# A change to a kernel

A Trainium2 kernel in raw Bass. Each change is traced through the code before it is run; then its result is given, and at the end why.

## The inputs

From the reference program:

~~~python
D_MODEL = 2048
BATCH = 1
SEQ = 256
DEPTH = 1
D_MIX = D_MODEL
D_SSM = D_MIX // 2
D_ATTN = D_MIX - D_SSM
HEAD_DIM = 64
N_HEADS = D_ATTN // HEAD_DIM
SSM_GROUP = 16
N_SSM_GROUPS = D_SSM // SSM_GROUP
SSM_STATE = 64
DILATIONS = ((128, 1), (512, 4), (2048, 16))
D_FF = ((8 * D_MODEL // 3 + 127) // 128) * 128
DT_MIN = 0.001
DT_MAX = 0.1
EPS = 1e-6
NEG_INF = -1e30
_first_inputs = first_inputs
_narrow_inputs = first_inputs
GRID_W = 64
CTX_LEN = 256
NH_A = 8
DK_A = 128
DV_A = 256
QK_A = NH_A * DK_A
V_A = NH_A * DV_A
CONV_W = 3
CHUNK = 64
M_INIT = -1e30
NH_B = 16
NKV_B = 4
HD_B = 128
Q_B = NH_B * HD_B
KV_B = NKV_B * HD_B
ROT_HALF = HD_B // 2
ROPE_THETA = 10000.0
Q_BLOCK = 128
ALPHA = (2 * DEPTH) ** 0.25
BETA = (8 * DEPTH) ** -0.25
KV_WIDTHS = (2 * QK_A, V_A, 4 * NH_A, KV_B, KV_B)
N_KV = 2 * QK_A + V_A + 4 * NH_A + 2 * KV_B
OUT_WIDTHS = (V_A, V_A, Q_B, Q_B, 2 * D_MODEL)
N_IN = N_KV + 2 * V_A + 2 * Q_B + 2 * D_MODEL
_drawn_inputs = setup_inputs
def setup_inputs(seed=0):
    out = dict(first_inputs(seed))
    for name, value in second_inputs(seed + 1).items():
        if name != "x":
            out[name + "_2"] = value
    return out
def setup_inputs(seed=0):
    import zlib
    import numpy as np
    out = dict(_drawn_inputs(seed))
    spreads = {}
    factors = {}
    for name, (base, spread) in spreads.items():
        noise = np.random.default_rng([zlib.crc32(name.encode()), seed]).standard_normal(out[name].shape)
        drawn = base * np.exp(spread * noise) if base else spread * noise
        out[name] = __import__('jax').numpy.asarray(drawn.astype(out[name].dtype))
    for name, factor in factors.items():
        out[name] = (out[name] * factor).astype(out[name].dtype)
    return out
~~~

## The kernel

This version passes the check below. Parts that the changes do not touch are left out, as marked.

~~~python
from contextlib import ExitStack
import numpy as np
import concourse.bass as bass
from concourse import mybir
F32 = mybir.dt.float32
F32R = mybir.dt.float32r
ALU = mybir.AluOpType
ACT = mybir.ActivationFunctionType
X_AXIS = mybir.AxisListType.X
P = 128
SEQ = 256
D = 2048
KT = D // P
D_FF = 5504
FT = D_FF // P
BLK = 512
HALF = D // 2
# ... lines 18 to 22 left out
EPS = 1e-6
SLOTS = 4
LEAD = 4
# ... lines 26 to 29 left out
NH_B, NKV_B, HD_B = 16, 4, 128
GRID_W = 64
ALPHA = 2.0 ** 0.25
GATE0 = 2 * NH_A * DK_A + NH_A * DV_A
KB0 = GATE0 + 4 * NH_A
JOBS = [("ffn1", None, None), ("w_u", 8, 2), ("w_qkv", 8, 6), ("glu", 4, 2), ("w_out", 8, 4), ("ffn2", None, None),
# ... lines 36 to 40 left out
def plan():
    chunk, pair, where = 0, 0, {}
    for name, nch, nb in JOBS:
# ... lines 44 to 48 left out
AT = plan()
TOTAL_CHUNKS = AT["end"][0]
class Steps:
    def __init__(self, eng, sem):
        self.eng, self.sem, self.n = eng, sem, 0
    def did(self, ins):
        self.n += 1
        ins.then_inc(self.sem, 1)
        return self.n
    def settle(self):
        self.eng.wait_ge(self.sem, self.n)
def build(nc, A, out):
    ctx = ExitStack()
    with ctx:
        def sem(name):
            return ctx.enter_context(nc.semaphore(name))
        top = [16512]
        def at(name, shape, dt=F32, offset=None):
            size = 4 * int(np.prod(shape[1:]))
            if offset is None:
                offset = top[0]
                top[0] += -(-size // 32) * 32
            assert offset + size <= 229344, (name, offset, size)
            return nc.alloc_sbuf_tensor_at(name, shape, dt, offset=offset)
# ... lines 73 to 79 left out
        resid = at("resid", [P, 2, D])
# ... lines 81 to 86 left out
        w_raw = at("w_raw", [P, SLOTS, 2 * BLK])
        w_hi = at("w_hi", [P, SLOTS, 2 * BLK], F32R)
        w_lo = at("w_lo", [P, SLOTS, 2 * BLK], F32R)
# ... lines 90 to 95 left out
        row_stats = at("row_stats", [P, 2, 4, 6])
        token_norm = at("token_norm", [P, 16])
        row_mv = token_norm[:, 0:4].rearrange("p (h v) -> p h v", h=2)
        norm_mean, norm_root, rstd, row_sq = (token_norm[:, 4 + 2 * n:6 + 2 * n] for n in range(4))
# ... lines 100 to 104 left out
        stage0 = top[0]
        r = Region(stage0)
# ... lines 107 to 110 left out
        ctx_nat = at("ctx_nat", [P, D], offset=r.o - 4 * 4 * BLK)
        ctx_tmp = at("ctx_tmp", [P, 4, P], offset=stage0_dscale)
        cx_stats = at("cx_stats", [P, 4, 6], offset=stage0_dscale)
        fin_row = at("fin_row", [P, D], offset=r.o - 4 * 4 * BLK)
        top_ffn = r.o
        acc = ctx.enter_context(nc.psum_tensor("acc", [P, 2, 2, BLK], F32))
        pst = ctx.enter_context(nc.psum_tensor("pst", [P, 4, BLK], F32))
        w_raw_ready = [sem(f"w_raw_ready{s}") for s in range(SLOTS)]
        w_hi_done, w_lo_done, w_used = sem("w_hi_done"), sem("w_lo_done"), sem("w_used")
        fetched = [sem("fetched_a"), sem("fetched_b")]
        consts_ready = sem("consts_ready")
        x_ready = [sem(f"x_ready{q}") for q in range(4)]
        tt_turned, tt_hi, tt_lo, pst_evac = sem("tt_turned"), sem("tt_hi"), sem("tt_lo"), sem("pst_evac")
        cn_mean, cn_root, cn_rstd = sem("cn_mean"), sem("cn_root"), sem("cn_rstd")
        dve_steps = sem("dve_steps")
        nt_square, nt_mean, nt_root, nt_diag = sem("nt_square"), sem("nt_mean"), sem("nt_root"), sem("nt_diag")
        nt_turned, nt_hi, nt_lo = sem("nt_turned"), sem("nt_hi"), sem("nt_lo")
        g_turned, g_hi_done, g_lo_done = sem("g_turned"), sem("g_hi_done"), sem("g_lo_done")
        c_loaded, c_silu = sem("c_loaded"), sem("c_silu")
        mod_ready = [sem("mod_ready0"), sem("mod_ready1")]
        mod_used, mod_copied, mod_picked, mod_added, mod_done = (
            sem("mod_" + n) for n in ("used", "copied", "picked", "added", "done"))
# ... lines 133 to 139 stand in the diff
            c = s if c is None else c
            if not isinstance(c, int) or c >= SLOTS:
# ... lines 142 to 161 stand in the diff
                c = None if i is None else i * k + s
                if eng is nc_act:
                    round_chunk(eng, s, c, None if i is None else i * (k // SLOTS) + s // SLOTS)
                else:
                    rest_chunk(eng, s, c)
        nc_act, nc_dve = nc.scalar, nc.vector
        def block_product(pe, s0, c0, hi, lo, par, nch, pair, between=None, turning=None, n=BLK, halves=False, first_k=0):
            pe.wait_ge(fetched[par], pair + 1)
            for j in range(nch):
                if turning is not None:
                    turning.before_chunk(j)
                pe.wait_ge(w_lo_done, c0 + j + 1)
                slot = (s0 + j) % SLOTS
                for kk in range(2):
                    k = 2 * j + kk
                    wh = w_hi[:, slot, kk * n:(kk + 1) * n]
                    wl = w_lo[:, slot, kk * n:(kk + 1) * n]
                    for h in range(2):
                        kx = (k + first_k) % (2 * nch)
                        xh, xl = hi[:, kx, h * P:(h + 1) * P], lo[:, kx, h * P:(h + 1) * P]
                        o = acc[:, par, h, 0:n]
                        pe.matmul(o, xh, wh, start=k == 0, stop=False)
                        pe.matmul(o, xh, wl, start=False, stop=False)
                        mm = pe.matmul(o, xl, wh, start=False, stop=k == 2 * nch - 1)
                    if halves and kk == 0:
                        between()
# ... lines 188 to 193 stand in the diff
        dscale_of["att"] = dscale_att
        def plan_turn(name, n, normed):
            turns[name] = (turn_count[0], turn_count[1], n, normed)
            turn_count[0] += n
            turn_count[1] += int(normed)
        for name, n, normed in (("att", 8, True), ("ssm", 8, True),
                                ("ha", 16, False), ("ob", 16, False), ("merge", 16, False)):
            plan_turn(name, n, normed)
        def norm_squares_act(act, src, junk):
            for h in range(2):
                act.activation(junk[:, h, :], src[:, h, :], ACT.Square,
                               accum_out=stat[:, h:h + 1]).then_inc(nt_square, 1)
        def norm_root_act(act, name):
            act.wait_ge(nt_mean, turns[name][1] + 1)
            act.activation(stat[:, 4:6], stat[:, 2:4], ACT.Sqrt).then_inc(nt_root, 1)
# ... lines 209 to 211 left out
        def norm_mean_dve(dve, name, width=D):
            dve.wait_ge(nt_square, 2 * (turns[name][1] + 1))
            dve.tensor_scalar(stat[:, 2:4], stat[:, 0:2], 1.0 / width, EPS, ALU.mult, ALU.add).then_inc(nt_mean, 1)
        def norm_diag_dve(dve, name):
            dve.wait_ge(nt_root, turns[name][1] + 1)
            steps.did(dve.reciprocal(stat[:, 6:8], stat[:, 4:6]))
# ... lines 218 to 221 left out
        def norm_dve(dve, name, width=D):
            norm_mean_dve(dve, name, width)
            norm_diag_dve(dve, name)
        def turn_act(act, name, gain=None, dst=0, bias=None, tiles=None):
            t0, _, n, _ = turns[name]
            for k in tiles or range(n):
                act.wait_ge(nt_turned, t0 + k + 1)
                o, i = operands(name)[0][:, dst + k, :], pst[:, (t0 + k) % 4, 0:SEQ]
                if bias is not None:
                    ins = act.activation(o, i, ACT.Identity, scale=gain[:, k:k + 1], bias=bias[:, k:k + 1])
                elif gain is not None:
                    ins = act.activation(o, i, ACT.Copy, scale=gain[:, k:k + 1])
                else:
                    ins = act.activation(o, i, ACT.Copy)
                ins.then_inc(nt_hi, 1)
        def turn_dve(dve, name, gain=None, dst=0, bias=None, tmp=None, tiles=None):
            t0, _, n, _ = turns[name]
            for k in tiles or range(n):
                dve.wait_ge(nt_hi, t0 + k + 1)
                o, i = operands(name)[1][:, dst + k, :], pst[:, (t0 + k) % 4, 0:SEQ]
                hi = operands(name)[0][:, dst + k, :].bitcast(F32)
# ... lines 243 to 354 left out
        def rows_mean_dve(dve, use):
# ... lines 356 to 361 left out
            dve.scalar_tensor_tensor(out=norm_mean, in0=row_mv[:, :, 1], scalar=EPS, in1=row_sq,
                                     op0=ALU.add, op1=ALU.add).then_inc(cn_mean, 1)
        def rows_root_act(act, use):
            act.wait_ge(cn_mean, use + 1)
            act.activation(norm_root, norm_mean, ACT.Sqrt).then_inc(cn_root, 1)
        def rows_rstd_dve(dve, use):
            dve.wait_ge(cn_root, use + 1)
            dve.reciprocal(rstd, norm_root).then_inc(cn_rstd, 1)
        class RowsFirst:
            def __init__(self, pe, use, loaded=None, ahead=0):
                self.pe, self.use, self.loaded, self.ahead = pe, use, loaded, ahead
            def before_chunk(self, j):
                for p in range(2 * j, 2 * j + 2) if j < 2 else (4, 5) if j == 2 else (6, 7) if j == 4 else ():
# ... lines 375 to 378 left out
                    if self.ahead and p % 2 == 0:
                        self.pe.wait_ge(fetched[1 - p // 2 % 2], AT["ffn2"][1] + 1)
# ... lines 381 to 384 left out
        class RowsAhead:
            def __init__(self, pe):
                self.pe, self.n = pe, 0
            def __call__(self):
                p = self.n - 26
                self.n += 1
                if 0 <= p < LEAD:
                    self.pe.wait_ge(fetched[1 - p // 2], AT["w_out"][1] + 2)
# ... lines 393 to 440 left out
        NB = 11
        LAST = D_FF - (NB - 1) * BLK
# ... lines 443 to 473 left out
        def mod_copy_act(act, blk):
            act.wait_ge(mod_used, blk * 8 + 8)
            act.activation(mod_nat[:], pst[:, 2, 0:SEQ], ACT.Copy).then_inc(mod_copied, 1)
# ... lines 477 to 500 left out
        def ffn_sp(sp, name, w_gate, w_up, w_down, between=None):
# ... lines 502 to 518 left out
        def hi_tiles(act, n_use, b):
            act.wait_ge(g_turned, b + (NB * n_use + 1))
            act.activation(g_hi[:, tiles_of(b), :], turned_tiles[:, 0:width(b) // P, :], ACT.Copy).then_inc(g_hi_done, 1)
        def lo_tiles(dve, n_use, b):
            dve.wait_ge(g_hi_done, b + (NB * n_use + 1))
            dve.tensor_tensor(g_lo[:, tiles_of(b), :], turned_tiles[:, 0:width(b) // P, :],
                              g_hi[:, tiles_of(b), :].bitcast(F32), ALU.subtract).then_inc(g_lo_done, 1)
        def turn_gated(pe, n_use, b, p):
            pe.wait_ge(fetched[1], p + 2)
# ... lines 528 to 533 left out
        def ffn_act(act, name, n_use):
            def it(b, s, c, p, i, blk):
# ... lines 536 to 543 left out
                act.wait_ge(w_used, c + 8)
                act.wait_ge(fetched[1], p + 1)
                for h in range(2):
                    ins = act.activation(silu_gate[:, h, 0:n], acc[:, 0, h, 0:n], ACT.Silu, scale=rstd[:, h:h + 1])
                ins.then_inc(fetched[0], 1)
# ... lines 549 to 560 left out
        def ffn_dve(dve, name, n_use, loaded=None):
            b0 = NB * n_use
            def it(b, s, c, p, i, blk):
# ... lines 564 to 572 left out
                dve.wait_ge(w_used, c + 16)
                dve.wait_ge(fetched[0], p + 2)
# ... lines 575 to 579 left out
                ins.then_inc(fetched[1], 1)
# ... lines 581 to 604 left out
        def down_evacuated(eng, q, p, n_use):
            if q % 2:
                eng.wait_ge(pst_evac, 2 * n_use + (q + 1) // 2)
            else:
                eng.wait_ge(fetched[q // 2], p + NB + 2)
# ... lines 610 to 613 left out
        def cx_turn_pe(pe, h, g, p0):
# ... lines 615 to 617 left out
            if n == 0:
                pe.wait_ge(fetched[0], p0 + NB + 2)
# ... lines 620 to 627 left out
        def cx_step_act(act, q, j):
            if (q, j) in CX_ROOT:
                act.wait_ge(cn_mean, CX_ROOT.index((q, j)) + 4)
                act.activation(norm_root[:, 0:1], norm_mean[:, 0:1], ACT.Sqrt).then_inc(cn_root, 1)
# ... lines 632 to 640 left out
        def cx_step_dve(dve, q, j):
            if q and j == LEAD + 1:
                dve.wait_ge(*((pst_evac, 2 + q // 2) if q % 2 == 0 else (fetched[q // 2], AT["ffn2"][1] + NB + 2)))
                rows_stats_dve(dve, q - 1)
            if (q, j) in CX_STATS:
# ... lines 646 to 651 left out
                dve.tensor_scalar(norm_mean[:, 0:1], row_mv[:, 0, 1:2], EPS, None, ALU.add).then_inc(cn_mean, 1)
            if (q, j) in CX_NORM:
                dve.wait_ge(cn_root, CX_NORM.index((q, j)) + 4)
                steps.did(dve.reciprocal(rstd[:, 0:1], norm_root[:, 0:1]))
                steps.settle()
                dve.tensor_scalar(ctx_nat[:], ctx_nat[:], row_mv[:, 0, 0:1], rstd[:, 0:1],
                                  ALU.subtract, ALU.mult).then_inc(cx_ready, 1)
            for h, g in cx_evacuations(q, j):
# ... lines 660 to 665 left out
                dve.tensor_tensor(act_lo[:, 4 * g:4 * g + 4, h * P:(h + 1) * P], ctx_tmp[:],
                                  act_hi[:, 4 * g:4 * g + 4, h * P:(h + 1) * P].bitcast(F32), ALU.subtract).then_inc(cx_lo, 1)
                dve.wait_ge(cx_lo, 4 * h + g + 1)
        def down_pe(pe, name, n_use, chained):
# ... lines 670 to 672 left out
            for q in range(4):
                if q % 2 == 0:
                    pe.wait_ge(fetched[q // 2], p0 + NB + 1)
                for j in range(DOWN_CHUNKS):
# ... lines 677 to 694 left out
                    pe.wait_ge(w_lo_done, s1 + DOWN_CHUNKS * q + j + 1)
                    slot = (s1 + DOWN_CHUNKS * q + j) % SLOTS
                    for k in range(2 * j, min(2 * j + 2, FT)):
                        wh = w_hi[:, slot, (k % 2) * BLK:(k % 2 + 1) * BLK]
                        wl = w_lo[:, slot, (k % 2) * BLK:(k % 2 + 1) * BLK]
# ... lines 700 to 705 left out
                    mm.then_inc(w_used, 1)
# ... lines 707 to 721 left out
        def down_dve(dve, name, n_use, chained):
            s0, p0 = AT[name]
            s1 = s0 + 16 * NB
            if chained:
                mod_scale_dve(dve)
                dve.wait_ge(sp_ready, 2)
                dve.reciprocal(pr(T1), pr(DEN)).then_inc(sp_recip, 1)
            for q in range(4):
                for j in range(LEAD, DOWN_CHUNKS + LEAD):
# ... lines 731 to 735 left out
                    elif q:
                        if j in (TURN_AT + LEAD, TURN_AT + LEAD + 1):
                            rows_lo_dve(dve, 1, 2 * q - 2 + j - TURN_AT - LEAD)
                        elif j == TURN_AT + LEAD + 2:
# ... lines 740 to 742 left out
                dve.wait_ge(w_used, s1 + DOWN_CHUNKS * (q + 1))
                o = resid[:, :, q * BLK:(q + 1) * BLK]
                ins = dve.scalar_tensor_tensor(out=o, in0=down_banks[q], scalar=0.5, in1=o,
                                               op0=ALU.mult, op1=ALU.add)
                ins.then_inc(pst_evac if q % 2 else fetched[q // 2], 1)
                if chained:
                    dve.wait_ge(*((pst_evac, (q + 1) // 2) if q % 2 else (fetched[q // 2], p0 + NB + 2)))
        def job(name):
            nch, nb = next((n, b) for j, n, b in JOBS if j == name)
            return AT[name] + (nch, nb)
        def pairs(eng, name, body, unrolled=False, peeled=0):
            s0, p0, nch, nb = job(name)
            if nb == 2 or unrolled or name == JOBS[-1][0]:
                for i in range(nb // 2):
                    s = s0 + 2 * nch * i
                    body(i, s, s, p0 + i)
            else:
                for i in range(peeled):
                    body(i, s0 + 2 * nch * i, s0 + 2 * nch * i, p0 + i)
                with eng.Fori(peeled, nb // 2) as i:
                    body(i, s0, i * (2 * nch) + s0, i + p0)
        def stream_sp(sp, name, w, col0, first_k=0):
            nch = job(name)[2]
            def body(i, s, c, p):
                for m in range(2):
                    for j in range(nch):
                        load_chunk(sp, s + nch * m + j, cols(w, (2 * j + first_k) % (2 * nch), (i * 2 + m) * BLK + col0),
                                   c + nch * m + j)
            pairs(sp, name, body, unrolled=bool(first_k))
        def stream_pe(pe, name, between=None, turning=None, halves=False, operand=None, flip=0, first_k=0):
            nch = job(name)[2]
# ... lines 774 to 779 stand in the diff
        def stream_split(eng, name, fetch=None, between=None, unrolled=False, after=None, late=None):
            nch = job(name)[2]
            waiting = []
            def fetch_waiting():
                for c, args in waiting:
                    eng.wait_ge(w_used, c)
                    fetch(*args)
                del waiting[:]
            def body(i, s, c, p):
                for m in range(2):
                    if late is not None:
                        for j in range(nch):
                            between()
                            if j == late:
                                fetch_waiting()
                            split_ahead(eng, s + nch * m, 2 * nch, None, nch, j + LEAD, j + LEAD + 1)
                        waiting.append((c + nch * (m + 1), (m, i * 2 + m, p)))
                        continue
                    if after is not None:
                        for j in range(nch):
                            split_ahead(eng, s + nch * m, 2 * nch, None, nch, j + LEAD, j + LEAD + 1)
                            after(eng, nch * m + j + LEAD)
                    elif between is None:
                        split_ahead(eng, s + nch * m, 2 * nch, None if isinstance(i, int) else i, nch)
                    else:
# ... lines 805 to 811 stand in the diff
            fetch_waiting()
        def spread(step, eng, steps, *names, skip=0, parts=1, early=None, tail=0):
            chunks = sum(job(name)[2] * job(name)[3] for name in names) * parts - skip - tail
            state = [-skip, 0]
            def between():
                if early is not None:
                    early(eng, state[0] + skip)
                state[0] += 1
                while state[1] < min(state[0] * steps // chunks, steps):
                    step(eng, state[1])
                    state[1] += 1
            return between
        r = Region(stage0)
        prj = r("prj", [P, 2, 3 * HALF])
        q_nat, k_nat, v_nat = (prj[:, :, n * HALF:(n + 1) * HALF] for n in range(3))
        att = q_nat
        turn_tmp = at("turn_tmp", [P, ST, FRAME // 2], offset=stage0 + 4 * 4 * HALF)
        u_t = r("u_t", [P, 8, SEQ])
        glu_in = at("glu_in", [P, 2, HALF], offset=r.o - 4 * 2 * HALF)
# ... lines 831 to 834 left out
        u_nat = at("u_nat", [P, 2, HALF], offset=r.o)
# ... lines 836 to 838 left out
        bs_re, bs_im = (at(n, [P, ST, 32], offset=stage0 + 4 * 2 * FT * SEQ + 4 * ST * 32 * k)
                        for k, n in enumerate(("bs_re", "bs_im")))
        cl_re0, cl_im0 = (at(n, [P, ST, 32], offset=16512 + 4 * 2 * D + 4 * KT * SEQ * k + 4 * 12 * SEQ)
                          for k, n in enumerate(("cl_re0", "cl_im0")))
        b_re0, b_im0 = (at(n, [P, 8, P], offset=16512 + 4 * 2 * D + 4 * KT * SEQ * k + 4 * 8 * SEQ)
                        for k, n in enumerate(("b_re0", "b_im0")))
# ... lines 845 to 848 left out
        mod_ring = [[at(f"mod_ring{u}{v}", [P, 2 * BLK], offset=o) for v, o in enumerate(offsets)]
                    for u, offsets in enumerate(((r.o, r.o + 4 * 2 * BLK), (top_ffn, mod_ring_top)))]
# ... lines 851 to 871 left out
        at_scores, at_max, at_probs, at_turned, at_copied, at_out, at_fetched = (
            sem("at_" + n) for n in ("scores", "max", "probs", "turned", "copied", "out", "fetched"))
# ... lines 874 to 878 left out
        def fetch_prj(act, dst):
            def fetch(m, blk, p):
# ... lines 881 to 883 left out
                ins.then_inc(fetched[m], 1)
# ... lines 885 to 887 left out
        def turn_qku_pe(pe, first, last, after):
            for m in range(2):
                pe.wait_ge(fetched[m], AT[after][1] + 1)
# ... lines 891 to 899 left out
        def turn_qku_fetch(eng, par, first, last, copy):
            for n, (dst, src, col, t) in enumerate(TQ):
                if n % 2 == par and first <= n < last:
# ... lines 903 to 907 left out
                    copy(o, i).then_inc(tq_fetched[par], 1)
# ... lines 909 to 913 left out
        def attention1_step_pe(pe, s):
            if s == 0:
                for par in range(2):
                    pe.wait_ge(y_stored[par], 2)
# ... lines 918 to 944 left out
        def attention1_step_act(act, s):
# ... lines 946 to 956 left out
            if 0 <= n < N_HEADS1:
# ... lines 958 to 960 left out
                act.activation(probs_t[:, n % 2, :], pst[:, 2 + n % 2, 0:3 * P], ACT.Copy).then_inc(at_copied, 1)
# ... lines 962 to 998 left out
        def ssm_params_pool(pool, steps):
            M, A_, S = ALU.mult, ALU.add, ALU.subtract
# ... lines 1001 to 1038 left out
            pool.tensor_tensor(pr(DEN), pr(DEN), pr(T1), A_).then_inc(sp_ready, 1)
# ... lines 1040 to 1113 left out
        def state_b_turn_pe(pe, part, p0):
            if part:
                pe.wait_ge(bs_stored, 2)
            else:
                pe.wait_ge(fetched[1], p0 + NB + 1)
# ... lines 1119 to 1122 left out
        def state_b_store_act(act, part):
            act.wait_ge(bs_turned, part + 1)
            for v in range(2):
                act.activation((bs_re, bs_im)[part][:, 16 * v:16 * v + 16, :],
                               acc[:, 1, v, :].rearrange("p (t o) -> p t o", t=16), ACT.Copy).then_inc(bs_stored, 1)
# ... lines 1128 to 1152 left out
        def lam_c_copy_act(act):
            act.wait_ge(lam_c, 1)
            act.wait_ge(w_used, AT["w_u"][0])
            act.activation(cl_re[:], cl_re0[:], ACT.Copy).then_inc(lam_c_done, 1)
            act.activation(cl_im[:], cl_im0[:], ACT.Copy).then_inc(lam_c_done, 1)
# ... lines 1158 to 1168 left out
        def lam_b_store_act(act, half):
            act.wait_ge(lam_b_turned, half + 1)
            for part, b in enumerate((lb_re, lb_im)):
                act.activation(b[:, 4 * half:4 * half + 4, :], pst[:, 2 + part, :].rearrange("p (c s) -> p c s", c=4),
                               ACT.Copy).then_inc(lam_b_stored, 1)
        def ssm_tables_pool(pool, steps):
            M, A_, S = ALU.mult, ALU.add, ALU.subtract
# ... lines 1176 to 1232 left out
        def ssm_half_pe(pe, n):
            i = n // 2
            if n == 0:
                for par in range(2):
                    pe.wait_ge(tq_fetched[par], 2)
# ... lines 1238 to 1267 left out
        def ssm_step_dve(dve, i):
            M, A_, S = ALU.mult, ALU.add, ALU.subtract
# ... lines 1270 to 1294 left out
        def ssm_steps_pool(pool, steps):
            M, A_, S = ALU.mult, ALU.add, ALU.subtract
# ... lines 1297 to 1312 left out
        def y_hi_act(act, n):
            act.activation(act_hi[:, 2 * n:2 * n + 2, :], u_t[:, 2 * n:2 * n + 2, :], ACT.Copy).then_inc(y_hi, 1)
        def y_lo_dve(dve, n):
            dve.wait_ge(y_hi, n + 1)
            dve.tensor_tensor(act_lo[:, 2 * n:2 * n + 2, :], u_t[:, 2 * n:2 * n + 2, :],
                              act_hi[:, 2 * n:2 * n + 2, :].bitcast(F32), ALU.subtract).then_inc(y_lo, 1)
        def y_turn_pe(pe):
            for par in range(2):
                pe.wait_ge(tq_fetched[par], 6)
# ... lines 1322 to 1327 left out
        def y_store(eng, par, copy):
            for h in range(2):
                eng.wait_ge(y_turned, 2 * par + h + 1)
                copy(ssm_y[:, h, par * BLK:(par + 1) * BLK], pst[:, 2 * par + h, :]).then_inc(y_stored[par], 1)
        def glu_pe(pe):
            s0, p0 = AT["glu"]
            for m in range(2):
                pe.wait_ge(fetched[m], p0 + 1)
            for m in range(2):
                if m:
                    pe.wait_ge(fetched[1], p0 + 2)
                for j in range(4):
                    if m == 0:
                        pe.wait_ge(y_lo, j + 1)
                    pe.wait_ge(w_lo_done, s0 + 4 * m + j + 1)
                    slot = (s0 + 4 * m + j) % SLOTS
                    for kk in range(2):
                        k = 2 * j + kk
                        wh, wl = w_hi[:, slot, kk * BLK:(kk + 1) * BLK], w_lo[:, slot, kk * BLK:(kk + 1) * BLK]
                        for h in range(2):
                            xh, xl = act_hi[:, k, h * P:(h + 1) * P], act_lo[:, k, h * P:(h + 1) * P]
# ... lines 1349 to 1352 left out
                    mm.then_inc(w_used, 1)
# ... lines 1354 to 1366 left out
        def glu_dve(dve):
            s0 = AT["glu"][0]
            for j in range(8):
                for s in range(ATT1_FIRST[j], ATT1_FIRST[j + 1]):
                    attention1_step_dve(dve, s)
                    if s == ATT1_FIRST[3]:
                        dve.wait_ge(w_used, s0 + 4)
# ... lines 1374 to 1381 left out
            dve.wait_ge(w_used, s0 + 8)
            glu_bias_dve(dve, 1)
        def glu_bias_dve(dve, m):
            dve.wait_ge(row_ready, 16)
            cs = slice(m * BLK, (m + 1) * BLK)
            dve.tensor_tensor(glu_in[:, :, cs], acc[:, 0, :, :],
                              row_bglu[:, cs].unsqueeze(1).broadcast_to([P, 2, BLK]), ALU.add).then_inc(fetched[1 - m], 1)
        def glu_sigmoid_act(act, m):
            act.wait_ge(fetched[1 - m], AT["w_out"][1] + 1)
            o = glu_in[:, :, m * BLK:(m + 1) * BLK]
            act.activation(o, o, ACT.Sigmoid).then_inc(glu_sig, 1)
        def glu_product_dve(dve, m):
            dve.wait_ge(glu_sig, m + 1)
            for par in range(2):
                dve.wait_ge(y_stored[par], 2)
# ... lines 1397 to 1404 left out
        def fetch_residual(dve):
            def fetch(m, blk, p):
# ... lines 1407 to 1410 left out
                dve.tensor_tensor(o, acc[:, 1 - m, :, :], o, ALU.add).then_inc(fetched[1 - m], 1)
# ... lines 1412 to 1435 left out
        area3 = r.o
        ha = r("ha", [P, 2, D])
# ... lines 1438 to 1441 left out
        ck_nat, ckb_nat, conv_acc_c = r("ck_nat", [P, 2, HALF]), r("ckb_nat", [P, 2, BLK]), r("conv_acc_c", [P, 4, SEQ])
        assert r.o <= area2
        cen, qk_nat = at("cen", [P, 2, D], offset=stage0), at("qk_nat", [P, 2, D], offset=area3)
        ux_t = at("ux_t", [P, KT, SEQ], offset=area3)
# ... lines 1446 to 1460 left out
        den = stat[:, 60:64].rearrange("p (a b) -> p a b", a=2)
        qb_nat, sg_a = at("qb_nat", [P, 2, D], offset=area1), at("sg_a", [P, 2, D], offset=area1)
        qb_t, sg_b = at("qb_t", [P, NH_B, SEQ], offset=area2), at("sg_b", [P, 2, D], offset=area2)
        ob = at("ob", [P, 2, D], offset=area4)
        r = Region(area5 + 4 * 2 * NKV_B * HD_B)
        rope_tmp = r("rope_tmp", [P, NH_B, 2, 32])
        hn = r("hn", [P, 3, 2 * NH_B])
        row2 = r("row2", [P, 3, 2 * NH_B])
        hn_keys = r("hn_keys", [P, 3, 2 * NKV_B])
        assert r.o <= top2
        probs2 = at("probs2", [P, 2, BLK], offset=area5)
# ... lines 1472 to 1477 stand in the diff
        gate_row, diag_g, ones_full = r("gate_row", [P, D]), r("diag_g", [P, 4, P]), r("ones_full", [P, P])
        assert r.o <= top2
        b2_consts, fin_loaded, mask_loaded, ln_loaded = (
            sem(n) for n in ("b2_consts", "fin_loaded", "mask_loaded", "ln_loaded"))
        ux_ready, ux_turned, ux_stored, ux_hi, ux_lo = (sem("ux_" + n) for n in ("ready", "turned", "stored", "hi", "lo"))
        gt_sel = sem("gt_sel")
        gt_prod, gt_pre, gt_ln, gt_rows, gt_exp_in, gt_exp, gt_w, gt_cols, gt_done = (
            sem("gt_" + n) for n in ("prod", "pre", "ln", "rows", "exp_in", "exp", "w", "cols", "done"))
        cv_turned, cv_acc, cv_silu = sem("cv_turned"), sem("cv_acc"), sem("cv_silu")
        ones_set = sem("ones_set")
        ks_turned, ks_scaled, ks_prod, ks_done = (sem("ks_" + n) for n in ("turned", "scaled", "prod", "done"))
# ... lines 1489 to 1495 left out
        a2_scores, a2_max, a2_probs, a2_turned, a2_out, a2_fetched = (
            sem("a2_" + n) for n in ("scores", "max", "probs", "turned", "out", "fetched"))
        a2_copied = sem("a2_copied")
        gr_diag, gr_row, gr_done = sem("gr_diag"), sem("gr_row"), sem("gr_done")
        end_done = sem("end_done")
        hr_sq, hr_ms, hr_root = (sem("hr_" + n) for n in ("sq", "ms", "root"))
        M_, A_, S_ = ALU.mult, ALU.add, ALU.subtract
        CK_STEPS = 8
        def ck_step_act(act, s):
            if s in (1, 5):
                act.wait_ge(cn_mean, 6 + s // 4)
                act.activation(norm_root, norm_mean, ACT.Sqrt).then_inc(cn_root, 1)
        def ck_step_dve(dve, s):
# ... lines 1509 to 1512 left out
            elif s == 2:
                dve.wait_ge(cn_root, 6)
                steps.did(dve.reciprocal(rstd, norm_root))
# ... lines 1516 to 1524 left out
            if s == 4:
# ... lines 1526 to 1529 left out
                dve.tensor_scalar(norm_mean, row_mv[:, :, 1], EPS, None, A_).then_inc(cn_mean, 1)
            elif s == 6:
                dve.wait_ge(cn_root, 7)
                steps.did(dve.reciprocal(rstd, norm_root))
                steps.settle()
            if s in (6, 7):
                h = s - 6
                dve.tensor_scalar(cen[:, h, :], resid[:, h, :], row_mv[:, h, 0:1], rstd[:, h:h + 1], S_, M_).then_inc(ux_ready, 1)
# ... lines 1538 to 1570 left out
        def ux_hi_act(act, p):
            if p < UX_PAIRS:
                act.activation(act_hi[:, 2 * p:2 * p + 2, :], ux_t[:, 2 * p:2 * p + 2, :], ACT.Copy).then_inc(ux_hi, 1)
        def ux_lo_dve(dve, p):
            if p < UX_PAIRS:
                dve.wait_ge(ux_hi, p + 1)
                dve.tensor_tensor(act_lo[:, 2 * p:2 * p + 2, :], ux_t[:, 2 * p:2 * p + 2, :],
                                  act_hi[:, 2 * p:2 * p + 2, :].bitcast(F32), S_).then_inc(ux_lo, 1)
# ... lines 1579 to 1628 left out
        def gates_dve_pre(dve, n_use):
            dve.wait_ge(gt_prod, 4 * (n_use + 1))
            dve.tensor_scalar(gate_pre[0:GP, :], pst[0:GP, 0, 0:SEQ], b_if_col[0:GP, :], None, A_).then_inc(gt_pre, 1)
# ... lines 1632 to 1680 left out
        CONVS = ((NH_A, conv_acc_c, 2), (0, conv_acc_x, 4))
# ... lines 1682 to 1691 left out
        def conv_step_dve(dve, use, g):
            w0, conv_acc, _ = CONVS[use]
# ... lines 1694 to 1788 left out
        def xv_step_pe(pe, s):
            if s == 0:
                pe.wait_ge(gt_pre, 2)
                for m in range(2):
                    pe.wait_ge(fetched[m], AT["x_v"][1] + 1)
# ... lines 1794 to 1917 left out
        def mlstm_step_dve(dve, half):
# ... lines 1919 to 1924 left out
            if s < NU:
# ... lines 1926 to 1928 left out
                dve.tensor_tensor(decay[:, s % 2, :, :], neg_mask[:, s % 2, :, :],
                                  m_bc[:, s % 2, 0:SEQ].unsqueeze(1).broadcast_to([P, 2, SEQ]), S_).then_inc(ml_mask, 1)
            if 1 <= s <= NU:
# ... lines 1932 to 1937 left out
                dve.scalar_tensor_tensor(out=o, in0=pst[:, 0, :].rearrange("p (a t) -> p a t", a=2),
                                         scalar=DK_A ** -0.5, in1=o, op0=M_, op1=M_).then_inc(ml_ws, 1)
        def head_norm_act(act):
            act.wait_ge(hr_ms, 1)
            act.activation(stat[:, 36:52], stat[:, 36:52], ACT.Sqrt).then_inc(hr_root, 1)
        def head_norm_dve(dve):
            dve.wait_ge(hr_sq, 2 * NH_A)
            dve.tensor_scalar(stat[:, 36:52], stat[:, 20:36], 1.0 / DV_A, EPS, M_, A_).then_inc(hr_ms, 1)
# ... lines 1946 to 1948 left out
        def gated_act(act, func, base):
            def fetch(m, blk, p):
                act.activation(acc[:, m, :, :], acc[:, m, :, :], func).then_inc(gate_ready, 1)
            return fetch
        def gated_dve(dve, dst, base, kind=None):
            def fetch(m, blk, p):
# ... lines 1955 to 1967 left out
                ins.then_inc(fetched[m], 1)
# ... lines 1969 to 1973 left out
        def qk_root_act(act, use, h):
            n, hs = qk_norm(use)[2], qk_norm(use)[4]
            act.wait_ge(hn_ms, 2 * use + h + 1)
            act.activation(hs[:, 1, h * n:(h + 1) * n], hs[:, 0, h * n:(h + 1) * n], ACT.Sqrt).then_inc(hn_root, 1)
# ... lines 1978 to 1980 left out
        def q_stored(eng, g):
            for m in range(2):
                eng.wait_ge(fetched[m], AT["x_q"][1] + 2 + g)
# ... lines 1984 to 1992 left out
        def q_root_act(act, g):
            act.wait_ge(hn_ms, 5 + g)
            act.activation(q_stat(1, g), q_stat(0, g), ACT.Sqrt).then_inc(hn_root, 1)
        def q_mean_dve(dve, g):
            dve.wait_ge(hn_sq, 2 * QH * (g + 1))
            dve.tensor_scalar(q_stat(0, g), q_stat(0, g), 1.0 / HD_B, EPS, M_, A_).then_inc(hn_ms, 1)
        def q_scale_dve(dve, g, h):
# ... lines 2000 to 2005 left out
            dve.tensor_tensor(x, x, q_stat(2, g)[:, h, :].unsqueeze(2).broadcast_to([P, QH, HD_B]), M_).then_inc(q_scaled, 1)
        def q_gain_pool(pool, g, h):
            pool.wait_ge(q_scaled, 2 * g + h + 1)
            x = qb_nat[:, h, D // 2 * g:D // 2 * (g + 1)].rearrange("p (n e) -> p n e", e=HD_B)
            pool.tensor_tensor(x, x, q_gain[:].unsqueeze(1).broadcast_to([P, QH, HD_B]), M_).then_inc(q_gained, 1)
# ... lines 2011 to 2027 left out
        def qk_part_dve(dve, use, h, part):
# ... lines 2029 to 2032 left out
            if part == 0:
                for m in range(2):
                    dve.wait_ge(fetched[m], AT[("x_qk", "x_o")[use]][1] + 1)
                steps.did(dve.tensor_tensor(y, src[:, h, :], src[:, h, :], M_))
                steps.settle()
            elif part == 1:
                steps.did(dve.tensor_reduce(sums, y.rearrange("p (n e) -> p n e", e=HD_B), X_AXIS, A_))
                steps.settle()
                dve.tensor_scalar(sums, sums, 1.0 / HD_B, EPS, M_, A_).then_inc(hn_ms, 1)
# ... lines 2042 to 2066 left out
        def qk_store_act(act, use, b):
# ... lines 2068 to 2071 left out
            act.activation(o, x, ACT.Copy).then_inc(hn_stored, 1)
# ... lines 2073 to 2139 left out
        def attention2_step_act(act, s):
# ... lines 2141 to 2148 left out
            if 0 <= u < NQ:
# ... lines 2150 to 2152 left out
                act.activation(probs2_t[:, u % 2, :], pst[:, 2, :], ACT.Copy).then_inc(a2_copied, 1)
        def attention2_step_dve(dve, s):
            u = s - 4
            if 0 <= u < NQ:
# ... lines 2157 to 2160 left out
                dve.tensor_scalar(ob[:, h, head * HD_B:(head + 1) * HD_B], pst[:, 3, 0:HD_B],
                                  row2[:, 2, u:u + 1], None, M_).then_inc(a2_fetched, 1)
            if s < NQ:
# ... lines 2164 to 2166 left out
                dve.tensor_scalar(row2[:, 0, s:s + 1], row2[:, 2, s:s + 1], -SCALE_B, None, M_).then_inc(a2_max, 1)
        def sg_fetch(act, sg):
            def fetch(m, blk, p):
                act.activation(sg[:, :, bass.ds(blk * BLK, BLK)], acc[:, m, :, :], ACT.Sigmoid).then_inc(fetched[m], 1)
            return fetch
        def ba_fetch(dve):
            def fetch(m, blk, p):
                o = sg_a[:, :, bass.ds(blk * BLK, BLK)]
                dve.tensor_tensor(o, o, acc[:, m, :, :], M_).then_inc(fetched[m], 1)
            return fetch
        bb_prod = sem("bb_prod")
        def bb_fetch(dve):
            def fetch(m, blk, p):
                o, g = (x[:, :, bass.ds(blk * BLK, BLK)] for x in (sg_a, sg_b))
                dve.tensor_tensor(g, g, acc[:, m, :, :], M_).then_inc(bb_prod, 1)
                dve.wait_ge(bb_prod, blk + 1)
                dve.tensor_tensor(o, o, g, A_).then_inc(fetched[m], 1)
            return fetch
        GR_STEPS = 5
        def gate_row_step_dve(dve, s):
# ... lines 2187 to 2190 left out
            else:
                dve.wait_ge(gr_row, s)
                dve.tensor_copy(gate_row[:, (s - 1) * BLK:s * BLK], pst[:, (s - 1) % 2, :]).then_inc(gr_done, 1)
            if s < 4:
                for t in range(4):
                    ins = dve.tensor_scalar(diag_g[:, t, :], ident[:], mod_col[:, 2 * KT + 4 * s + t, 0:1], None, M_)
# ... lines 2197 to 2203 left out
                    mm = pe.matmul(pst[:, s % 2, t * P:(t + 1) * P], ones_full[:], diag_g[:, t, :], start=True, stop=True)
                mm.then_inc(gr_row, 1)
        def wo_fetch(dve):
            def fetch(m, blk, p):
                t = sg_b[:, :, bass.ds(blk * BLK, BLK)]
                o = resid[:, :, bass.ds(blk * BLK, BLK)]
                g = gate_row[:, bass.ds(blk * BLK, BLK)].unsqueeze(1).broadcast_to([P, 2, BLK])
                dve.tensor_tensor(t, acc[:, m, :, :], g, M_).then_inc(bb_prod, 1)
                dve.wait_ge(bb_prod, blk + 5)
                dve.scalar_tensor_tensor(out=o, in0=o, scalar=ALPHA, in1=t, op0=M_, op1=A_).then_inc(fetched[m], 1)
                dve.wait_ge(fetched[m], p + 2)
# ... lines 2215 to 2240 stand in the diff
        B2_ROWS = ((q_gain[:], "q_norm_w_2"), (k_gain[:], "k_norm_w_2"))
        N_B2 = len(B2_LOADS) + len(B2_COLS) + len(B2_ROWS)
        block = ctx.enter_context(nc.Block())
        @block.sync
        def _(sp):
            sp.dma_start(ident[:], A["ident"]).then_inc(consts_ready, 16)
            sp.dma_start(gains[:].rearrange("p a k -> p (a k)"), A["gains"]).then_inc(consts_ready, 16)
            ffn_sp(sp, "ffn1", A["ffn1_w_gate"], A["ffn1_w_up"], A["ffn1_w_down"], load_rows)
            stream_sp(sp, "w_u", A["w_in"], 3 * HALF)
            stream_sp(sp, "w_qkv", A["w_in"], 0)
            stream_sp(sp, "glu", A["ssm_w_glu"], 0)
            stream_sp(sp, "w_out", A["w_out"], 0, first_k=8)
            ffn_sp(sp, "ffn2", A["ffn2_w_gate"], A["ffn2_w_up"], A["ffn2_w_down"])
            win2 = A["w_in_2"]
            for name, col in (("ctx_k", DK_A * NH_A), ("ctx_v", 2 * DK_A * NH_A), ("ctx_kv", KB0), ("x_qk", 0),
                              ("x_v", 2 * DK_A * NH_A), ("x_kv", KB0)) + tuple(
                    (n, KB0 + BLK * b) for n, b in (("x_o", 2), ("x_q", 10), ("x_z", 6), ("x_ga", 18), ("x_zb", 14), ("x_gb", 22))):
                stream_sp(sp, name, win2, col)
# ... lines 2259 to 2268 stand in the diff
            for j in range(LEAD):
                rows_hi_act(act, 0, j)
                round_chunk(act, j)
            ffn_act(act, "ffn1", 0)
            down_act(act, "ffn1", 0, True)
            stream_split(act, "w_u", fetch_prj(act, u_nat), after=mix_step_act)
            stream_split(act, "w_qkv", fetch_prj(act, prj),
                         spread(ssm_step_act, act, SSM_STEPS, "w_qkv", skip=SSM_SKIP, early=input_turns_act, tail=2))
            act.wait_ge(ssm_gelu, 8)
            act.wait_ge(w_used, AT["glu"][0])
            for n in range(4):
                y_hi_act(act, n)
            turn_qku_fetch(act, 0, 4, 12, lambda o, i: act.activation(o, i, ACT.Copy))
            y_store(act, 0, lambda o, i: act.activation(o, i, ACT.Copy))
# ... lines 2283 to 2290 left out
            act.wait_ge(w_used, AT["ffn2"][0])
            for p in range(LEAD):
# ... lines 2293 to 2296 left out
            def store(place):
                def fetch(m, blk, p):
                    act.activation(place(blk), acc[:, m, :, :], ACT.Copy).then_inc(fetched[m], 1)
                return fetch
            def store_values(dst):
                def fetch(m, blk, p):
                    act.activation(dst[:, :, bass.ds(blk * 2, 2), 0:DV_A],
                                   acc[:, m, :, :].rearrange("p h (n v) -> p h n v", v=DV_A), ACT.Copy).then_inc(fetched[m], 1)
                return fetch
# ... lines 2306 to 2338 left out
        def _(dve):
            nonlocal steps
            steps = Steps(dve, dve_steps)
            dve.sem_inc(fetched[0], 1)
            dve.sem_inc(fetched[1], 1)
# ... lines 2344 to 2375 left out
            dve.tensor_reduce(gate_sel[:], ident[:].rearrange("p (g c) -> p c g", c=4 * NH_A), X_AXIS, A_).then_inc(gt_sel, 1)
# ... lines 2377 to 2403 left out
        def _(pe):
# ... lines 2405 to 2443 left out
        def _(pool):
            steps = Steps(pool, pool_steps)
            pool.wait_ge(w_used, 8)
# ... lines 2447 to 2452 left out
            pool.wait_ge(w_used, AT["w_u"][0])
# ... lines 2454 to 2468 left out
            pool.wait_ge(w_used, AT["ffn2"][0])
# ... lines 2470 to 2485 left out
            pool.dma_start(ln_w_row[:], A["ln_w_2"].partition_broadcast(P)).then_inc(ln_loaded, 16)
            pool.dma_start(ln_b_row[:], A["ln_b_2"].partition_broadcast(P)).then_inc(ln_loaded, 16)
# ... lines 2488 to 2556 left out
~~~

## The check

Each version is built for the chip and then run in the instruction-level simulator with its race detector on. The run must end, and the outputs must be finite and agree with the reference within bounds. A version can fail by a data race, a semaphore race, a deadlock, NaN or inf, wrong values, a read of memory that it has not written, or a refusal by the build. The simulator fills memory that was never written with NaN and refuses most reads of bytes that still belong to an earlier tile.

## Change 1, to the kernel above

~~~diff
--- before.py
+++ after.py
@@ -133,7 +133,7 @@
         cx_loaded, cx_ready, cx_turned, cx_hi, cx_lo = (
             sem("cx_" + n) for n in ("loaded", "ready", "turned", "hi", "lo"))
         steps = None
-        out_done = sem("out_done")
+        out_done, half_done = sem("out_done"), sem("half_done")
         def cols(w, k0, col, n=BLK):
             return w.rearrange("(k p) n -> p k n", p=P)[:, k0:k0 + 2, bass.ds(col, n)]
         def load_chunk(sp, s, src, c=None):
@@ -142,20 +142,25 @@
                 sp.wait_ge(w_lo_done, c - SLOTS + 1)
             view = w_raw[:, s % SLOTS, 0:src.shape[1] * src.shape[2]].rearrange("p (k n) -> p k n", k=src.shape[1])
             sp.dma_start(view, src).then_inc(w_raw_ready[s % SLOTS], 16)
+        LAST = TOTAL_CHUNKS - 8
+        def weight_tiles(s):
+            if LAST <= s < LAST + LEAD:
+                return last_hi[:, s - LAST, :], last_lo[:, s - LAST, :]
+            return w_hi[:, s % SLOTS, :], w_lo[:, s % SLOTS, :]
         def round_chunk(act, s, c=None, q=None):
             if s >= TOTAL_CHUNKS:
                 return
             act.wait_ge(w_raw_ready[s % SLOTS], 16 * ((s // SLOTS if q is None else q) + 1))
             c = s if c is None else c
             if not isinstance(c, int) or c >= SLOTS:
-                act.wait_ge(w_used, c - SLOTS + 1)
-            act.activation(w_hi[:, s % SLOTS, :], w_raw[:, s % SLOTS, :], ACT.Copy).then_inc(w_hi_done, 1)
+                act.wait_ge(w_used, c - SLOTS + 1 if s < LAST + LEAD else s - 7)
+            act.activation(weight_tiles(s)[0], w_raw[:, s % SLOTS, :], ACT.Copy).then_inc(w_hi_done, 1)
         def rest_chunk(dve, s, c=None):
             if s >= TOTAL_CHUNKS:
                 return
             dve.wait_ge(w_hi_done, (s if c is None else c) + 1)
-            dve.tensor_tensor(w_lo[:, s % SLOTS, :], w_raw[:, s % SLOTS, :],
-                              w_hi[:, s % SLOTS, :].bitcast(F32), ALU.subtract).then_inc(w_lo_done, 1)
+            hi, lo = weight_tiles(s)
+            dve.tensor_tensor(lo, w_raw[:, s % SLOTS, :], hi.bitcast(F32), ALU.subtract).then_inc(w_lo_done, 1)
         def split_ahead(eng, s0, k, i, nch, first=LEAD, last=None):
             for j in range(first, nch + LEAD if last is None else last):
                 s = s0 + j
@@ -188,6 +193,23 @@
                 mm.then_inc(w_used, 1)
                 if between is not None:
                     between()
+        def last_product(pe, hi, lo, par, pair):
+            pe.wait_ge(fetched[par], pair + 1)
+            for h in range(2):
+                for j in range(8):
+                    pe.wait_ge(w_lo_done, LAST + j + 1)
+                    wh, wl = weight_tiles(LAST + j)
+                    for kk in range(2):
+                        k, cs = 2 * j + kk, slice(kk * BLK, (kk + 1) * BLK)
+                        xh, xl = hi[:, k, h * P:(h + 1) * P], lo[:, k, h * P:(h + 1) * P]
+                        o = acc[:, par, h, :]
+                        pe.matmul(o, xh, wh[:, cs], start=k == 0, stop=False)
+                        pe.matmul(o, xh, wl[:, cs], start=False, stop=False)
+                        mm = pe.matmul(o, xl, wh[:, cs], start=False, stop=k == 15)
+                    if h:
+                        mm.then_inc(w_used, 1)
+                if h == 0:
+                    mm.then_inc(half_done, 1)
         turns = {}
         turn_count = [0, 0, 0]
         dscale_of = {"ssm": dscale}
@@ -774,6 +796,9 @@
             x_hi, x_lo = (act_hi, act_lo) if operand is None else operands(operand)
             def body(i, s, c, p):
                 for m in range(2):
+                    if s + nch * m == LAST:
+                        last_product(pe, x_hi, x_lo, m, p)
+                        continue
                     block_product(pe, s + nch * m, c + nch * m, x_hi, x_lo, (m + flip) % 2, nch, p, between,
                                   turning if isinstance(i, int) and i == 0 and m == 0 else None, halves=halves, first_k=first_k)
             pairs(pe, name, body, between is not None, 0 if turning is None else 1)
@@ -805,7 +830,7 @@
                         for j in range(nch):
                             between()
                             split_ahead(eng, s + nch * m, 2 * nch, None, nch, j + LEAD, j + LEAD + 1)
-                    if fetch is not None:
+                    if fetch is not None and s + nch * m < LAST:
                         eng.wait_ge(w_used, c + nch * (m + 1))
                         fetch(m, i * 2 + m, p)
             pairs(eng, name, body, between is not None or unrolled)
@@ -1472,6 +1497,7 @@
         probs2_t = at("probs2_t", [P, 2, BLK], offset=area5 + 4 * 2 * NKV_B * HD_B)
         ob_hi = at("ob_hi", [P, KT, SEQ], F32R, offset=area3)
         ob_lo = at("ob_lo", [P, KT, SEQ], F32R, offset=stage0)
+        last_hi, last_lo = (at(n, [P, LEAD, 2 * BLK], F32R, offset=o) for n, o in (("last_hi", area3), ("last_lo", stage0)))
         r = Region(area4)
         ln_w_row, ln_b_row = r("ln_w_row", [P, D]), r("ln_b_row", [P, D])
         r = Region(area5)
@@ -2215,26 +2241,38 @@
                 rows_stats_dve(dve, blk)
             return fetch
         def end_act(act):
-            act.wait_ge(cn_mean, 8)
-            act.activation(norm_root, norm_mean, ACT.Sqrt).then_inc(cn_root, 1)
-        END_PARTS = tuple((h, slice(c * HALF, (c + 1) * HALF)) for h in range(2) for c in range(2))
+            for h in range(2):
+                act.wait_ge(cn_mean, 8 + h)
+                act.activation(norm_root[:, h:h + 1], norm_mean[:, h:h + 1], ACT.Sqrt).then_inc(cn_root, 1)
+        END_PARTS = ((0, 0, HALF), (0, HALF, D), (1, 0, HALF), (1, HALF, 3 * BLK), (1, 3 * BLK, D))
         def end_dve(dve):
-            steps.settle()
+            dve.wait_ge(ln_loaded, 32)
+            tail = slice(3 * BLK, D)
             for h in range(2):
+                if h:
+                    dve.wait_ge(w_used, TOTAL_CHUNKS)
+                else:
+                    dve.wait_ge(half_done, 1)
+                t, o = sg_b[:, h, tail], resid[:, h, tail]
+                steps.did(dve.tensor_tensor(t, acc[:, 1, h, :], gate_row[:, tail], M_))
+                steps.settle()
+                steps.did(dve.scalar_tensor_tensor(out=o, in0=o, scalar=ALPHA, in1=t, op0=M_, op1=A_))
+                steps.settle()
+                steps.did(dve.bn_stats(row_stats[:, h, 3, :], o))
+                steps.settle()
                 steps.did(dve.bn_aggr(row_mv[:, h, :], row_stats[:, h, :, :]))
-            steps.settle()
-            dve.tensor_scalar(norm_mean, row_mv[:, :, 1], EPS, None, A_).then_inc(cn_mean, 1)
-            dve.wait_ge(ln_loaded, 32)
-            for n, (h, cs) in enumerate(END_PARTS):
-                o = resid[:, h, cs]
-                steps.did(dve.scalar_tensor_tensor(out=o, in0=o, scalar=row_mv[:, h, 0:1], in1=ln_w_row[:, cs],
-                                                   op0=S_, op1=M_))
-                if n == 0:
-                    dve.wait_ge(cn_root, 8)
-                    steps.did(dve.reciprocal(rstd, norm_root))
-                steps.settle()
-                dve.scalar_tensor_tensor(out=o, in0=o, scalar=rstd[:, h:h + 1], in1=ln_b_row[:, cs],
-                                         op0=M_, op1=A_).then_inc(end_done, 1)
+                steps.settle()
+                dve.tensor_scalar(norm_mean[:, h:h + 1], row_mv[:, h, 1:2], EPS, None, A_).then_inc(cn_mean, 1)
+                for n, (_, a, b) in enumerate(part for part in END_PARTS if part[0] == h):
+                    o = resid[:, h, a:b]
+                    steps.did(dve.scalar_tensor_tensor(out=o, in0=o, scalar=row_mv[:, h, 0:1], in1=ln_w_row[:, a:b],
+                                                       op0=S_, op1=M_))
+                    if n == 0:
+                        dve.wait_ge(cn_root, 8 + h)
+                        steps.did(dve.reciprocal(rstd[:, h:h + 1], norm_root[:, h:h + 1]))
+                    steps.settle()
+                    dve.scalar_tensor_tensor(out=o, in0=o, scalar=rstd[:, h:h + 1], in1=ln_b_row[:, a:b],
+                                             op0=M_, op1=A_).then_inc(end_done, 1)
         B2_LOADS = ((gate_w[:], "gate_w"), (conv_w[:], "conv_w"),
                     (conv_b[:], "conv_b"), (mh_col[:], "mh_col"), (rope[:], "rope"))
         B2_COLS = ((b_if_col[0:4 * NH_A, :], "b_if_2"),)
@@ -2259,10 +2297,10 @@
             stream_sp(sp, "ba", A["w_branch_a_2"], 0)
             stream_sp(sp, "bb", A["w_branch_b_2"], 0)
             stream_sp(sp, "wo", A["w_out_2"], 0)
-            for n, (h, cs) in enumerate(END_PARTS):
+            for n, (h, a, b) in enumerate(END_PARTS):
                 sp.wait_ge(end_done, n + 1)
-                sp.dma_start(out.rearrange("(h p) d -> p h d", p=P)[:, h, cs], resid[:, h, cs]).then_inc(out_done, 16)
-            sp.wait_ge(out_done, 64)
+                sp.dma_start(out.rearrange("(h p) d -> p h d", p=P)[:, h, a:b], resid[:, h, a:b]).then_inc(out_done, 16)
+            sp.wait_ge(out_done, 16 * len(END_PARTS))
         @block.scalar
         def _(act):
             act.wait_ge(consts_ready, 32)
~~~

### Trace

1. Hunk by hunk.
- 133: semaphore `half_done`.
- 142: `LAST = TOTAL_CHUNKS - 8`; `weight_tiles`; `round_chunk` gets a second wait value and `weight_tiles(s)[0]` as destination; `rest_chunk` uses both tiles.
- 188: `last_product`, which reads the weight tiles, writes `acc[:, par, h]`, increments `w_used` and `half_done`.
- 774: `stream_pe` calls `last_product` when `s + nch * m == LAST`.
- 805: `stream_split` skips the `w_used` wait and the fetch when `s + nch * m >= LAST`.
- 1472: `last_hi` at `area3` and `last_lo` at `stage0`, each `[P, 4, 1024]` F32R, 16 KiB per partition.
- 2215: `end_act`, `END_PARTS` (five parts) and `end_dve` redone per token half.
- 2259: five output DMAs, final wait 80.

2. First place: the new name. `LAST = TOTAL_CHUNKS - 8` stands at the indentation of `def load_chunk`, so it is a local of `build`. Is it the only binding? A printed line later in the same function, at the same indentation, reads `LAST = D_FF - (NB - 1) * BLK` right after `NB = 11`. Its value is 5504 - 10*512 = 384. Both bind one local. `weight_tiles`, `round_chunk`, `last_product`, `stream_pe`'s body and `stream_split`'s body are closures, which read the cell when called. Their calls come from the engine functions under `block`, defined after line 2240, long after the second binding. So every new test sees 384.

3. What does 384 mean as a chunk? An ffn job has 11 blocks of 16 chunks (`s1 = s0 + 16 * NB`), then 4 * `DOWN_CHUNKS`. FT is 43, two k per chunk, so `DOWN_CHUNKS` is 22: 176 + 88 = 264. The order is ffn1 0..263, w_u 264..279, w_qkv 280..327, glu 328..335, w_out 336..367, ffn2 368..631. After ffn2 come ctx_k and the rest, all at 632 and above. Chunk 384 therefore opens block 1 of ffn2, and the intended last eight chunks lie far beyond it.

4. `weight_tiles` at 384..387: `LAST <= s < LAST + LEAD` is 384 <= s < 388. ACT rounds such a chunk into `last_hi[:, 0..3, :]` and DVE writes `last_lo`. Who reads those tiles? Only `last_product` asks `weight_tiles` on PE. `block_product` still reads `w_hi[:, slot, ...]` and `w_lo[:, slot, ...]`, with slot (384 + j) % 4 = 0..3. Those slots keep chunks 380..383, so block 1 of ffn2 would multiply stale weights if it runs through `block_product`; the ffn2 caller is left out. The values are finite but wrong. `last_lo` at `stage0` also covers the ffn area: `bs_re` is placed at `stage0 + 4 * 2 * FT * SEQ`, past two FT x SEQ float tensors. That fits `g_hi` and `g_lo`, whose placement lines are left out.

5. The wait in `round_chunk`: `c - SLOTS + 1 if s < LAST + LEAD else s - 7`. From s = 388 on it is s - 7. Take s = 548 (slot 0), in ffn2's down part, which begins at 368 + 176 = 544. The old value was 545, meaning PE had finished chunk 544, the previous holder of slot 0. The new value is 541, which says only that chunk 540 is done. PE's `down_pe` reads `w_hi[:, slot, ...]` for 544 and increments `w_used` afterwards. ACT writes `w_hi[:, 0, :]` for 548 after `w_raw_ready` and `w_used >= 541`.

6. Does another chain restore that order? `w_raw_ready` comes from the load, and `load_chunk` waits `w_lo_done >= c - 3`, which is DVE's split of chunk 544. DVE's split waits `w_hi_done`, an ACT event. None of these passes through PE's reads of 544. Engines run on their own streams and synchronise only through semaphores, as the Trainium skill's architecture page says. `rest_chunk` has no `w_used` wait of its own; it relied on ACT's, so DVE's write of `w_lo` loses the order too. Middle trip, s = 600: wait 593, needed 597. Last of ffn2, s = 631: wait 624, needed 628. Each is four chunks short.

7. Could other ACT waits cover it? `down_act` is left out, and occasional waits there on q boundaries could order some chunks. Covering all 88 would need a PE wait per chunk, which was the role of the line just weakened. So the write into a slot that PE may still read stands as a race. In looped streams, s stays at its first-trip value while c is a register, so s - 7 is a constant there and orders still less.

8. The fetch skip: `if fetch is not None and s + nch * m < LAST`. For jobs before ffn2, s is at most 367, so they fetch as before. For ctx_k and later, s >= 632, so the fetch never runs on the paths that reach this line. `store(place)` holds the `.then_inc(fetched[m], 1)`, and `block_product` opens with `pe.wait_ge(fetched[par], pair + 1)`. With the increments gone, PE stops within a job or so after ffn2. The `late` path continues before that line, but `between is None`, `after` and plain `between` reach it. This is a certain hang, later in time than step 5.

9. `stream_pe`: `s + nch * m == LAST` asks for 384. Stream jobs have starts up to 367 or from 632, so it never matches. `last_product` is never emitted and `half_done` is never incremented, while `end_dve` does `dve.wait_ge(half_done, 1)`. That is a second hang, at the tail.

10. Remaining places. `END_PARTS` are (0,0,1024), (0,1024,2048), (1,0,1024), (1,1024,1536), (1,1536,2048): together all of D for both halves. Five `end_done` increments match SP's waits 1..5, and 16 * 5 = 80 matches the final wait. `end_act` waits `cn_mean` 8 then 9, and DVE increments once per half. Operands are legal: `acc` is the only PSUM input of its `tensor_tensor`. The tail is internally consistent; the trouble is the name.

11. Does the build refuse anything? A rebound Python local is legal. `last_hi[:, s - LAST, :]` is indexed 0..3. The values s - 7 are positive. `width(b)` and similar uses keep 384. No refusal shows.

12. Weighing. The rebound `LAST` makes three faults. The shortened `w_used` wait acts during ffn2: ACT and DVE overwrite `w_hi` and `w_lo` slots with nothing ordering them after PE's reads. The missing fetches hang the run after ffn2. Stale weights in ffn2 would by themselves give finite but wrong values. The unordered slot overwrite is met first by a race detector, so a data race is forecast, with the hang as the nearest alternative.

Verdict before the run: it fails with a data race (chance of passing: 2 in 100).

### Result

The version failed with a data race.

~~~text
RaceCondition: Single-core race (core 0)
WRITE(w_hi_57) without proper synchronization with prior op READ(w_hi_57) which is PE instruction #7621, but this WRITE is only synchronized with PE instructions through #7615.
Prior Instruction I-15961 :  PE Matmult out=[dt.float32@acc_set+512:[[2048, 128], [1, 384]]] in=[dt.float32r@w_hi_57_set:[[4096, 128], [1, 384]], dt.float32r@act_lo_51_set+128:[[4096, 128], [1, 128]]] start_tensor_calc=False stop_tensor_calc=False tile_size=(128, 128) tile_position=(0, 0) 
Current Instruction I-4829 : ACT Activation wait:S[w_used]>=525 out=[dt.float32r@w_hi_57_set:[[4096, 128], [1, 1024]]] in=[dt.float32@w_raw_56_set:[[4096, 128], [1, 1024]], 0, 1, 0] func=ActivationFunctionType.Copy  update:S[w_hi_done]++1
~~~

## Trying a fix

Steps 2 and 5 found it. The 384 columns mark ffn2's block 10. ACT's `w_used>=525` is `s - 7` at s = 532, slot 0. PE #7621 reads slot 0 for the product of chunk 528, needing 529. A separate name for `TOTAL_CHUNKS - 8` mends every new use and leaves the ffn width intact.

~~~diff
--- before.py
+++ after.py
@@ -143,8 +143,8 @@
             view = w_raw[:, s % SLOTS, 0:src.shape[1] * src.shape[2]].rearrange("p (k n) -> p k n", k=src.shape[1])
             sp.dma_start(view, src).then_inc(w_raw_ready[s % SLOTS], 16)
-        LAST = TOTAL_CHUNKS - 8
+        TAIL_START = TOTAL_CHUNKS - 8
         def weight_tiles(s):
-            if LAST <= s < LAST + LEAD:
-                return last_hi[:, s - LAST, :], last_lo[:, s - LAST, :]
+            if TAIL_START <= s < TAIL_START + LEAD:
+                return last_hi[:, s - TAIL_START, :], last_lo[:, s - TAIL_START, :]
             return w_hi[:, s % SLOTS, :], w_lo[:, s % SLOTS, :]
         def round_chunk(act, s, c=None, q=None):
@@ -154,5 +154,5 @@
             c = s if c is None else c
             if not isinstance(c, int) or c >= SLOTS:
-                act.wait_ge(w_used, c - SLOTS + 1 if s < LAST + LEAD else s - 7)
+                act.wait_ge(w_used, c - SLOTS + 1 if s < TAIL_START + LEAD else s - 7)
             act.activation(weight_tiles(s)[0], w_raw[:, s % SLOTS, :], ACT.Copy).then_inc(w_hi_done, 1)
         def rest_chunk(dve, s, c=None):
@@ -198,6 +198,6 @@
             for h in range(2):
                 for j in range(8):
-                    pe.wait_ge(w_lo_done, LAST + j + 1)
-                    wh, wl = weight_tiles(LAST + j)
+                    pe.wait_ge(w_lo_done, TAIL_START + j + 1)
+                    wh, wl = weight_tiles(TAIL_START + j)
                     for kk in range(2):
                         k, cs = 2 * j + kk, slice(kk * BLK, (kk + 1) * BLK)
@@ -797,5 +797,5 @@
             def body(i, s, c, p):
                 for m in range(2):
-                    if s + nch * m == LAST:
+                    if s + nch * m == TAIL_START:
                         last_product(pe, x_hi, x_lo, m, p)
                         continue
@@ -831,5 +831,5 @@
                             between()
                             split_ahead(eng, s + nch * m, 2 * nch, None, nch, j + LEAD, j + LEAD + 1)
-                    if fetch is not None and s + nch * m < LAST:
+                    if fetch is not None and s + nch * m < TAIL_START:
                         eng.wait_ge(w_used, c + nch * (m + 1))
                         fetch(m, i * 2 + m, p)
~~~

All eight special chunks now lie at the end of `wo`. The first four use `last_hi` and `last_lo`; each of the other four waits `s - 7`, which covers its slot's previous holder s - 8. Earlier fetches return and `half_done` is incremented. The new risk is the tail, now run for the first time: the tiles at `area3` and `stage0` must not meet the operands of `wo`, whose placement is left out. A pass is likelier than not. Chance of passing: 80 in 100.

The patched version passed the check.

The run confirms that separating the two values closes the race, that neither hang remains, and that the new tail's place in `area3` and `stage0` passes the check. The patch cures the fault, adds no wait and gives up nothing of the change; it was not run on a chip. That tail was a guess at left-out placements, which the pass bears out. The renames in `stream_pe`, `last_product` and `stream_split` were not tested alone.

## Why change 1 failed

A Python closure reads a variable of its enclosing function when it is called, so the later `LAST = D_FF - (NB - 1) * BLK` governs every engine function. Before the change, `act.wait_ge(w_used, c - SLOTS + 1)` protected the slot. A chip would be harmed too: the Trainium skill's architecture page says that engines are ordered only by semaphores, so ACT could overwrite weights that PE is still reading.

The trace in hindsight. Step 2 decided it by finding the second binding; steps 5 and 6 followed it to the shortened wait. Their example lies in the down part, while the reported pair lies in the last gate block, with the same shortfall of four.

False, step 12: "makes three faults". The steps name four: stale weights (4), the short wait (5), skipped fetches (8), and `last_product` never emitted, which leaves `half_done` at 0 (9). Also false, step 7: "Covering all 88 would need a PE wait per chunk"; a wait for `w_used` of at least s before each group of four chunks that starts at s would cover all four slots.

Step 4's stale read rested on the left-out ffn2 caller and step 7 on the left-out `down_act`. The failing run settles only the race; it did not reach a verdict on stale weights or either hang. The patched version passes with all four mended, since the same rename corrects the tests in `weight_tiles`, `round_chunk`, `stream_pe` and `stream_split`.

To carry over. When a change adds a local that nested functions read, search the whole enclosing function for any other binding of that name, then evaluate the closures' waits and tests with the value it holds when they are called.
